# A change to a kernel

A Trainium2 kernel in Tile. Each change is traced through the code before it is run; then its result is given, and at the end why.

## The inputs

From the reference program:

~~~python
D_MODEL = 1024
BATCH = 1
SEQ = 256
DEPTH = 2
GRID_W = 64
CTX_LEN = 256
HEAD_DIM = 64
ROPE_BASE = 10000.0
RMS_EPS = 1e-6
QBLOCK = 128
NEG_INF = -1e30
N_MOD = 6
NA_HEADS = 8
NA_KR = 8
NA_KC = 16
SWA_HEADS = 8
SWA_KV_HEADS = 2
SWA_GROUP = SWA_HEADS // SWA_KV_HEADS
SWA_WINDOW = 128
MLA_HEADS = 8
MLA_Q_RANK = 256
MLA_KV_RANK = 128
MLA_NOPE = 64
MLA_ROPE = 32
MLA_V = 64
DIFF_HEADS = 4
DIFF_QK = 64
DIFF_V = 2 * DIFF_QK
PEER_HEADS = 8
PEER_NKEYS = 128
PEER_EXPERTS = PEER_NKEYS * PEER_NKEYS
PEER_DQ = 256
PEER_TOPK = 16
PEER_TBLOCK = 128
AB_SPLITS = (NA_HEADS * HEAD_DIM,) * 3 + (SWA_HEADS * HEAD_DIM, SWA_KV_HEADS * HEAD_DIM, SWA_KV_HEADS * HEAD_DIM)
AB_IN = sum(AB_SPLITS)
CD_SPLITS = (MLA_Q_RANK, MLA_KV_RANK, MLA_ROPE, DIFF_HEADS * 2 * DIFF_QK, DIFF_HEADS * 2 * DIFF_QK, DIFF_HEADS * DIFF_V)
CD_IN = sum(CD_SPLITS)
MIX_WIDTH = NA_HEADS * HEAD_DIM + SWA_HEADS * HEAD_DIM
kernel_name = 'hybrid_prefix_na_swa_mla_diff_peer'
def setup_inputs(seed: int = 0) -> dict:
    key = jax.random.key(seed)
    ks = iter(jax.random.split(key, 32))
    n_even = (DEPTH + 1) // 2
    n_odd = DEPTH // 2
    def normal(shape, scale):
        return jax.random.normal(next(ks), shape, jnp.float32) * scale
    def gain(shape):
        return 1.0 + 0.02 * jax.random.normal(next(ks), shape, jnp.float32)
    D = D_MODEL
    return {
        'x': normal((BATCH, SEQ, D), 1.0),
        'c': normal((BATCH, D), 1.0),
        'ctx': normal((BATCH, CTX_LEN, D), 1.0),
        'c_ctx': normal((D,), 1.0),
        'ada_w': normal((DEPTH, D, N_MOD * D), 0.5 * D ** -0.5),
        'ada_b': normal((DEPTH, N_MOD * D), 0.02),
        'norm1_g': gain((DEPTH, D)),
        'norm2_g': gain((DEPTH, D)),
        'w_out': normal((DEPTH, MIX_WIDTH, D), MIX_WIDTH ** -0.5),
        'peer_wq': normal((DEPTH, D, PEER_HEADS * PEER_DQ), D ** -0.5),
        'peer_keys': normal((DEPTH, 2, PEER_NKEYS, PEER_DQ // 2), (PEER_DQ // 2) ** -0.5),
        'peer_u': normal((DEPTH, PEER_EXPERTS, D), D ** -0.5),
        'peer_v': normal((DEPTH, PEER_EXPERTS, D), PEER_HEADS ** -0.5),
        'ab_w_in': normal((n_even, D, AB_IN), D ** -0.5),
        'na_rpb': normal((n_even, NA_HEADS, 2 * NA_KR - 1, 2 * NA_KC - 1), 0.2),
        'swa_sink': normal((n_even, SWA_HEADS), 0.5),
        'cd_w_in': normal((n_odd, D, CD_IN), D ** -0.5),
        'mla_q_norm_g': gain((n_odd, MLA_Q_RANK)),
        'mla_w_uq': normal((n_odd, MLA_Q_RANK, MLA_HEADS * (MLA_NOPE + MLA_ROPE)), MLA_Q_RANK ** -0.5),
        'mla_kv_norm_g': gain((n_odd, MLA_KV_RANK)),
        'mla_w_ukv': normal((n_odd, MLA_KV_RANK, MLA_HEADS * (MLA_NOPE + MLA_V)), MLA_KV_RANK ** -0.5),
        'diff_lambda': normal((n_odd, 4, DIFF_QK), 0.1),
        'diff_subln_g': gain((n_odd, DIFF_V)),
        'final_norm_g': gain((D,)),
    }
def setup_inputs(seed=0):
    import zlib
    import numpy as np
    out = dict(_drawn_inputs(seed))
    spreads = {}
    factors = {'norm1_g': 8.0,
     'norm2_g': 4.332,
     'na_rpb': 8.0,
     'swa_sink': 8.0,
     'mla_q_norm_g': 8.0,
     'mla_kv_norm_g': 8.0,
     'diff_subln_g': 8.0,
     'final_norm_g': 2.903}
    for name, (base, spread) in spreads.items():
        noise = np.random.default_rng([zlib.crc32(name.encode()), seed]).standard_normal(out[name].shape)
        drawn = base * np.exp(spread * noise) if base else spread * noise
        out[name] = jnp.asarray(drawn.astype(out[name].dtype))
    for name, factor in factors.items():
        out[name] = (out[name] * factor).astype(out[name].dtype)
    return out
~~~

## The kernel

This version passes the check below. Parts that the changes do not touch are left out, as marked.

~~~python
import math
from contextlib import ExitStack
import numpy as np
import concourse.bass as bass
import concourse.tile as tile
from concourse import mybir
from concourse._compat import with_exitstack
F = mybir.dt.float32
R = mybir.dt.float32r
H = mybir.dt.float16
I32 = mybir.dt.int32
U32 = mybir.dt.uint32
AF = mybir.ActivationFunctionType
OP = mybir.AluOpType
AX = mybir.AxisListType
PSUM = bass.MemoryType.PSUM
DRAM = bass.MemoryType.DRAM
D = 1024
NCH = 128
EPS = 1e-6
NEG = -1e30
FMIN = -3e38
LAM_INIT = 0.8 - 0.6 * math.exp(-0.3)
MLA_SCALE = 96 ** -0.5
LAG = (25, 40)
LATE = 12
RW = 3
ADA_LOAD = 4
EARLY = (1, 1)
AGRP = (2,)
YLAG = (3, 3)
ADA_WAIT = 2
GPIPE = 2
FSTEP = 2
GSCALE = 16384.0
TAIL = (4, 5)
RSTEP = 4
U_AHEAD = (1, 2)
CAND = ((0, 1, 16, 0), (1, 3, 8, 16), (4, 4, 4, 40), (8, 8, 1, 56))
CAND_LO = (0, 16, 24, 32, 40, 44, 48, 52, 56, 57, 58, 59, 60, 61, 62, 63)
PK = {}
# ... lines 42 to 46 left out
PK_W = _o
CK = {}
# ... lines 49 to 52 left out
CK_W = _o
M_BUFS = {
# ... lines 55 to 57 left out
W_BUFS = {"rt": 8, "ijgt": 1, "gl": 1, "stage": 2, "a2": 2}
MAIN = {"v": 3, "vs": 4, "g": 2, "w2": 3}
GAT = {"gr": 6, "hn": 1, "ga": 1, "idx": 1, "ix": 3}
WB = (5, 6)
M_PS = {"s2": 2, "b": 4}
P_PS = {"b": 8}
class Phase:
    def __init__(self, tc, name, bufs, space=None):
        self.stack, self.bufs = ExitStack(), bufs
        kw = {} if space is None else {"space": space}
        self.pool = self.stack.enter_context(tc.tile_pool(name=name, bufs=1, reuse_waits="tile", **kw))
    def t(self, tag, shape, dtype=F, name=None):
        return self.pool.tile(list(shape), dtype, name=name or tag, tag=tag, bufs=self.bufs[tag])
    def close(self):
        self.stack.close()
class Kernel:
    def __init__(self, ctx, tc, A, out, dbg=None):
        self.tc, self.nc, self.A, self.out, self.dbg = tc, tc.nc, A, out, dbg or {}
        self.cp = ctx.enter_context(tc.tile_pool(name="consts", bufs=1))
        self.hp = ctx.enter_context(tc.tile_pool(name="hpool", bufs=2))
        self.wp = ctx.enter_context(tc.tile_pool(name="wpool", bufs=1))
        self.dp = ctx.enter_context(tc.tile_pool(name="dram", bufs=1, space=DRAM))
    def const(self, shape, dtype=F, name="c"):
        return self.cp.tile(shape, dtype, name=name, tag=name, bufs=1)
    def small(self, shape, name):
        return self.cp.tile(shape, F, name=name, tag="small", bufs=32)
    def wraw_t(self):
        return self.wp.tile([128, 1024], F, name="w", tag="w", bufs=WB[0])
    def wsp_t(self):
        return self.wp.tile([128, 1024], R, name="ws", tag="ws", bufs=WB[1])
    def hpair(self):
        return (self.hp.tile([128, 8, 512], R, name="hh", tag="H"), self.hp.tile([128, 8, 512], R, name="hl", tag="H"))
    def ps(self, shape=(128, 512)):
        return self.pq.t("b", shape, name="p")
    def show(self, name, ap, dst=None):
        if name in self.dbg:
            d = self.dbg[name]
            self.nc.sync.dma_start(dst(d) if dst else d, ap)
    def pk(self, n):
        o, w = PK[n]
        return self.pkt[:, o:o + w]
    def ck(self, n):
        o, w = CK[n]
        return self.ckt[:, o:o + w]
    def start_weights(self):
        A = self.A
        q = []
        for v in (0, 1):
            q += self.ada_specs(0, v)
        q += [(("win", b), A["ab_in"][b], 1024, True) for b in range(14)]
        q += [(("av", b), A["ab_v"][b], 1024, True) for b in range(4)]
        for v in (2, 3, 4):
            q += self.ada_specs(0, v)
        q += [(("wout0", b), A["w_out"][0, b], 1024, True) for b in range(8)]
        q += self.ada_specs(0, 5)
        q += [(("wq0", b), A["wq"][0, b], 1024, True) for b in range(16)]
        for v in (0, 1):
            q += self.ada_specs(1, v)
        self.w1_at = len(q)
        q += self.ada_specs(1, 2)
        q += [(("ckv", b), A["cd_ckv"][b], 768, True) for b in range(4)]
        q += [(("cdin", b), A["cd_in"][b], 1024, True) for b in range(9)]
        q += [(("dv", b), A["cd_v"][b], 1024, True) for b in range(4)]
        q += [(("uq", 0), A["uq_n"], 1024, True), (("uq", 1), A["uq_r"], 512, True), (("ukv", 0), A["ukv"], 1024, True)]
        for v in (3, 4):
            q += self.ada_specs(1, v)
        q += [(("wout1", b), A["w_out"][1, b], 1024, True) for b in range(8)]
        q += self.ada_specs(1, 5)
        q += [(("wq1", b), A["wq"][1, b], 1024, True) for b in range(16)]
        self.wq_, self.wl, self.wsp, self.wt = q, 0, 0, 0
        self.wraw, self.whi = {}, {}
        self.w_end = self.w1_at
    def ada_specs(self, l, v):
        return [(("ada", l, b), self.A["ada_w"][l, b], 1024, False) for b in range(8 * v, 8 * v + 8)]
    def w_load(self, upto):
        while self.wl < min(upto, self.w_end):
            key, ap, w, split = self.wq_[self.wl]
            t = self.wraw_t()
            self.nc.sync.dma_start(t[:, :w], ap)
            self.wraw[self.wl] = t
            self.wl += 1
    def split(self, raw, hi, lo):
        self.nc.scalar.copy(hi, raw)
        self.nc.vector.tensor_tensor(lo, raw, hi.bitcast(F), op=OP.subtract)
    def w_split(self, upto):
        while self.wsp < min(upto, self.w_end):
            key, ap, w, split = self.wq_[self.wsp]
            if split:
                t = self.wraw.pop(self.wsp)
                h, o = self.wsp_t(), self.wsp_t()
                self.split(t[:, :w], h[:, :w], o[:, :w])
                self.whi[self.wsp] = (h, o)
            self.wsp += 1
    def take(self, key, load=4, split=1):
        i = self.wt
        assert self.wq_[i][0] == key, (self.wq_[i][0], key)
        self.w_load(i + 1 + load)
        self.w_split(i + 1 + split)
        self.wt += 1
        return self.whi.pop(i) if i in self.whi else self.wraw.pop(i)
    def mm3(self, out, lh, ll, rh, rl, start, stop):
        m = self.nc.tensor.matmul
        m(out, lh, rh, start=start, stop=False)
        m(out, lh, rl, start=False, stop=False)
        m(out, ll, rh, start=False, stop=stop)
    def proj_t(self, key, hh, hl, c=512, **kw):
        wh, wl = self.take(key, **kw)
        p = self.ps()
        for k in range(8):
            b = slice(k * 128, (k + 1) * 128)
            self.mm3(p[:, :c], wh[:, b], wl[:, b], hh[:, k, :c], hl[:, k, :c], k == 0, k == 7)
        return p
    def proj_n(self, name, hh, hl, width, nt=4):
        ps = [self.ps() for _ in range(nt)]
        for b in range(4):
            wh, wl = self.take((name, b))
            for q in range(2):
                c = slice(q * width, (q + 1) * width)
                for t in range(nt):
                    tt = slice(t * 128, (t + 1) * 128)
                    self.mm3(ps[t][:, :width], hh[:, 2 * b + q, tt], hl[:, 2 * b + q, tt],
                             wh[:, c], wl[:, c], b == 0 and q == 0, b == 3 and q == 1)
        return ps
    def transpose(self, out, x):
        self.nc.tensor.transpose(out, x, self.ck("ident"))
    def ada(self, l, v, pool):
        nc = self.nc
        gate = v in (2, 5)
        if not gate:
            o = self.mod[l, v] = self.const([128, 8, 2], name=f"mod{l}{v}")
        for half in range(2):
            n = 2 * v + half
            cols = slice(n * 512, n * 512 + 512)
            bt = pool.t("a2", [128, 512], name="bt")
            nc.gpsimd.memset(bt, 0.0)
            nc.sync.dma_start(bt[0:2, :], self.A["ada_b"][l, cols].partition_broadcast(2))
            rt = pool.t("a2", [128, 512], name="ar")
            p = self.ps()
            for b in range(4):
                w = self.take(("ada", l, 4 * n + b), load=ADA_LOAD)
                for q in range(2):
                    for j in range(4):
                        k = 2 * j + q
                        nc.tensor.matmul(p[32 * j:32 * j + 32, b * 128:(b + 1) * 128], self.cs[:, k, :],
                                         w[:, k * 128:(k + 1) * 128], start=(q == 0), stop=(q == 1),
                                         tile_position=(0, 32 * j))
                if b % 2:
                    yield
            nc.vector.tensor_tensor(rt, p, bt, op=OP.add)
            for _ in range(ADA_WAIT):
                yield
            if gate:
                for s in range(2 if l == 0 else 1):
                    g = pool.t("a2", [128, 512], name="gbo")
                    p = self.ps()
                    nc.tensor.matmul(p, self.ck("selb")[:, s * 128:(s + 1) * 128], rt, start=True, stop=True)
                    nc.scalar.copy(g, p)
                    nc.sync.dma_start(self.gb[l, v // 3, s][:, half * 512:half * 512 + 512], g)
                    yield
                continue
            p = self.ps([128, 8])
            for k in range(4):
                nc.tensor.matmul(p[:, 2 * k:2 * k + 2], rt[:, k * 128:(k + 1) * 128], self.ck("sel"),
                                 start=True, stop=True)
            oh = o[:, half * 4:half * 4 + 4, :]
            ph = p.rearrange("p (k s) -> p k s", s=2)
            if v in (0, 3):
                nc.vector.tensor_copy(oh, ph)
            else:
                g = self.pk("n%d_%d" % (1 if v == 1 else 2, l))[:, half * 4:half * 4 + 4]
                nc.vector.scalar_tensor_tensor(oh, ph, 1.0, g[:, :, None].to_broadcast([128, 4, 2]), op0=OP.add,
                                               op1=OP.mult)
            yield
    def rstd(self, ss, n, width):
        nc = self.nc
        m = self.small([128, n], "rsm")
        nc.vector.tensor_scalar(m, ss, 1.0 / width, EPS, op0=OP.mult, op1=OP.add)
        o = self.small([128, n], "rso")
        nc.gpsimd.tensor_tensor(o, m, self.mhalf[:, :n], op=OP.pow)
        return o
    def norm_mod(self, xs, l, vsh, vsc, filler=()):
        nc = self.nc
        T = len(xs)
        xn = []
        for t, x in enumerate(xs):
            ss = self.small([128, 1], "ss")
            n = self.m.t("q4", [128, 1024], name="xn")
            nc.scalar.activation(n, x, AF.Square, accum_out=ss)
            rs = self.rstd(ss, 1, D)
            nc.vector.tensor_scalar(n, x, rs, None, op0=OP.mult)
            xn.append(n)
        for _ in filler:
            pass
        hh, hl = self.hpair()
        sh, sc = self.mod[l, vsh], self.mod[l, vsc]
        for k in range(8):
            p = self.ps()
            for t in range(T):
                self.transpose(p[:, t * 128:(t + 1) * 128], xn[t][:, k * 128:(k + 1) * 128])
            fu = self.m.t("h2", [128, 512], name="fu")
            for s in range(T // 2):
                c = slice(s * 256, s * 256 + 256)
                nc.scalar.activation(hh[:, k, c], p[:, c], AF.Identity, bias=sh[:, k, s:s + 1],
                                     scale=sc[:, k, s:s + 1])
                nc.vector.tensor_scalar(fu[:, c], p[:, c], sc[:, k, s:s + 1], sh[:, k, s:s + 1],
                                        op0=OP.mult, op1=OP.add)
            c = slice(0, T * 128)
            nc.vector.tensor_tensor(hl[:, k, c], fu[:, c], hh[:, k, c].bitcast(F), op=OP.subtract)
        return hh, hl
    def rope(self, x, p, perm, cos, sin, n):
        self.nc.scalar.copy(x[:, :n], p[:, :n])
        self.rope_end()
        self.roping = (x, perm, cos, sin)
    def rope_end(self):
        nc = self.nc
        if self.roping is None:
            return
        x, perm, cos, sin = self.roping
        self.roping = None
        p2 = self.ps([128, 256])
        nc.tensor.matmul(p2, perm, x[:, :256], start=True, stop=True)
        t = self.m.t("h2", [128, 256], name="rt")
        nc.vector.tensor_tensor(t, p2, sin, op=OP.mult)
        nc.vector.tensor_tensor(x[:, :256], x[:, :256], cos, op=OP.mult)
        nc.vector.tensor_tensor(x[:, :256], x[:, :256], t, op=OP.add)
    def out_proj(self, l, yh, yl, src, T):
        nc = self.nc
        gs, xs = [], []
        for t in range(T):
            x = self.m.t("q4", [128, 1024], name="x")
            nc.sync.dma_start(x, src[t])
            xs.append(x)
        for s in range(T // 2):
            g = self.m.t("g4", [128, 1024], name="gb")
            nc.sync.dma_start(g, self.gb[l, 0, s])
            gs.append(g)
        for half in range(2):
            c = slice(half * 512, half * 512 + 512)
            ps = [self.ps() for _ in range(T)]
            for b in range(4):
                wh, wl = self.take(("wout%d" % l, half * 4 + b))
                for q in range(2):
                    wc = slice(q * 512, q * 512 + 512)
                    for t in range(T):
                        tt = slice(t * 128, (t + 1) * 128)
                        self.mm3(ps[t], yh[:, 2 * b + q, tt], yl[:, 2 * b + q, tt], wh[:, wc],
                                 wl[:, wc], b == 0 and q == 0, b == 3 and q == 1)
            for t in range(T):
                tmp = self.m.t("h2", [128, 512], name="yt")
                nc.vector.tensor_tensor(tmp, ps[t], gs[t // 2][:, c], op=OP.mult)
                nc.vector.tensor_tensor(xs[t][:, c], xs[t][:, c], tmp, op=OP.add)
        return xs
    def probs1(self, P, S, scale, sink=None, bias=None):
        nc = self.nc
        mx = self.small([128, 2], "mx")
        if bias is not None:
            for s in range(2):
                nc.vector.tensor_tensor_reduce(P[:, s], S[:, s], bias[s], 1.0, FMIN, OP.add, OP.max, mx[:, s:s + 1])
            src = P
        else:
            nc.vector.tensor_reduce(mx, S, axis=AX.X, op=OP.max)
            src = S
        nm = self.small([128, 2], "nm")
        nc.vector.tensor_scalar(nm, mx, -scale, None, op0=OP.mult)
        if sink is not None:
            nc.vector.tensor_tensor(nm, nm, sink, op=OP.min)
        sm = self.small([128, 4], "sm")
        for s in range(2):
            nc.scalar.activation(P[:, s], src[:, s], AF.Exp, bias=nm[:, s:s + 1], scale=scale,
                                 accum_out=sm[:, s:s + 1])
        if sink is not None:
            d = self.small([128, 2], "dsk")
            nc.vector.tensor_tensor(d, nm, sink, op=OP.subtract)
            nc.scalar.activation(sm[:, 2:4], d, AF.Exp)
        return sm
    def probs2(self, sm, sink):
        nc = self.nc
        if sink is not None:
            nc.vector.tensor_tensor(sm[:, 0:2], sm[:, 0:2], sm[:, 2:4], op=OP.add)
        rc = self.small([128, 2], "rc")
        nc.vector.reciprocal(rc, sm[:, 0:2])
        return rc
    def flip(self, x, nk, eng):
        p = self.ps([128, nk, 128])
        for k in range(nk):
            self.transpose(p[:, k, :], x[:, k * 128:(k + 1) * 128])
        t = self.m.t("PT", [128, nk, 128])
        if eng:
            self.nc.vector.tensor_copy(t, p)
        else:
            self.nc.scalar.copy(t, p)
        return t
    def mixer0(self, xs):
        nc = self.nc
        A = self.A
        hh, hl = self.norm_mod(xs, 0, 0, 1)
        self.show("h0", hh.bitcast(F))
        rp = self.m.t("rp", [128, 4, 256])
        nc.sync.dma_start(rp, A["rope"])
        mask = self.m.t("mask", [128, 2, 512])
        nc.sync.dma_start(mask, A["swamask"])
        qk = []
        for b in range(13):
            if b % 2 == 0:
                pair = self.m.t("q4", [128, 2, 512], name="qk")
            p = self.proj_t(("win", b), hh, hl)
            x = pair[:, b % 2, :]
            if b >= 8:
                self.rope(x, p, self.ck("r64"), rp[:, 0, :], rp[:, 1, :], 512)
            else:
                nc.scalar.copy(x, p)
            qk.append(x)
        p = self.proj_t(("win", 13), hh, hl)
        bvt = self.m.t("h2", [128, 512], name="bvt")
        nc.scalar.copy(bvt, p)
# ... lines 373 to 382 left out
        def fill():
            for v in (2, 3, 4):
                yield from self.ada(0, v, self.m)
        filler = fill()
        def unit_s(kind, c, qs, ctx):
            qT = qk[c] if kind == "a" else qk[8 + c]
            kT = qk[4 + c] if kind == "a" else qk[12]
            k0 = 256 if ctx else 0
            S = self.pq.t("s2", [128, 2, 512])
            for s in range(2):
                nc.tensor.matmul(S[:, s, k0:512], qT[64 * s:64 * s + 64, qs * 128:qs * 128 + 128],
                                 kT[64 * s:64 * s + 64, k0:512], start=True, stop=True, tile_position=(64 * s, 0))
            return S[:, :, k0:512]
        def unit_p(kind, c, qs, ctx, S):
            P = self.m.t("P", [128, 2, 512])[:, :, :256 if ctx else 512]
# ... lines 398 to 408 left out
        def unit_n(kind, c, qs, ctx, P, sm, sink):
            rc = self.probs2(sm, sink)
            for s in range(2):
                nc.vector.tensor_scalar(P[:, s], P[:, s], rc[:, s:s + 1], None, op0=OP.mult)
            return P
        def unit_y(kind, c, qs, ctx, P):
            nk = 2 if ctx else 4
            y = self.ps([128, 128])
            PT = [self.flip(P[:, s], nk, s) for s in range(2)]
# ... lines 418 to 430 left out
        S, P, N = {}, {}, {}
        for i in range(n + YLAG[0]):
            if i < n:
                S[i] = unit_s(*units[i])
            next(filler, None)
            if 0 <= i - 1 < n:
                P[i - 1] = unit_p(*units[i - 1], S.pop(i - 1))
            if 0 <= i - 2 < n:
                N[i - 2] = unit_n(*units[i - 2], *P.pop(i - 2))
            if 0 <= i - YLAG[0] < n:
                unit_y(*units[i - YLAG[0]], N.pop(i - YLAG[0]))
        for _ in filler:
            pass
        return self.out_proj(0, yh, yl, A["x"], 4)
    def mixer1(self, xs):
        nc = self.nc
        A = self.A
        hh, hl = self.norm_mod(xs, 1, 0, 1, self.ada(1, 2, self.m))
        rp = self.m.t("rp", [128, 4, 256])
        nc.sync.dma_start(rp, A["rope"])
        lam = self.lam
        r64 = (self.ck("r64"), rp[:, 0, :], rp[:, 1, :])
        r32 = (self.ck("r32"), rp[:, 2, :], rp[:, 3, :])
        ckv = self.proj_n("ckv", hh, hl, 384)
        nat = []
        for t in range(4):
            x = self.m.t("h2", [128, 384], name="nat")
            p = ckv[t]
            j = self.m.t("h2", [128, 384], name="j")
            ss = self.small([128, 2], "css")
            if t < 2:
                nc.scalar.activation(j[:, :256], p[:, :256], AF.Square, accum_out=ss[:, 0:1])
                rq = self.rstd(ss[:, 0:1], 1, 256)
                nc.vector.tensor_scalar(x[:, :256], p[:, :256], rq, None, op0=OP.mult)
            nc.scalar.activation(j[:, 256:], p[:, 256:384], AF.Square, accum_out=ss[:, 1:2])
            rk = self.rstd(ss[:, 1:2], 1, 128)
            nc.vector.tensor_scalar(x[:, 256:], p[:, 256:384], rk, None, op0=OP.mult)
            nat.append(x)
        qnh = self.m.t("h2", [128, 2, 256], R, name="qnh")
        qnl = self.m.t("h2", [128, 2, 256], R, name="qnl")
        kvh = self.m.t("h2", [128, 512], R, name="kvh")
        kvl = self.m.t("h2", [128, 512], R, name="kvl")
        qf = self.m.t("h2", [128, 2, 256], name="qf")
        kf = self.m.t("h2", [128, 512], name="kf")
        p = self.ps([128, 2, 256])
        for k in range(2):
# ... lines 477 to 484 left out
        for t in range(4):
            self.transpose(p[:, t * 128:(t + 1) * 128], nat[t][:, 256:])
        g = self.pk("kvn")
        nc.scalar.activation(kvh, p, AF.Copy, scale=g)
        nc.vector.tensor_scalar(kf, p, g, None, op0=OP.mult)
        nc.vector.tensor_tensor(kvl, kf, kvh.bitcast(F), op=OP.subtract)
        kr = self.m.t("h2", [128, 512], name="kr")
        self.rope(kr, self.proj_t(("cdin", 0), hh, hl), *r32, 512)
        dq, dk = [], []
        for b in range(4):
            if b % 2 == 0:
                pair = self.m.t("h2", [128, 2, 256], name="dqp")
            x = pair[:, b % 2, :]
            self.rope(x, self.proj_t(("cdin", 1 + b), hh, hl, c=256), *r64, 256)
            dq.append(x)
        for b in range(4):
            if b % 2 == 0:
                pair = self.m.t("q4", [128, 2, 512], name="dkp")
            x = pair[:, b % 2, :]
            self.rope(x, self.proj_t(("cdin", 5 + b), hh, hl), *r64, 512)
            dk.append(x)
        dv = [self.m.t("q4", [128, 2, 512], name="dv") for _ in range(2)]
        for t, p in enumerate(self.proj_n("dv", hh, hl, 512)):
            self.rope_end()
            nc.scalar.copy(dv[t // 2][:, t % 2, :], p)
        wh, wl = self.take(("uq", 0))
# ... lines 511 to 521 left out
        wh, wl = self.take(("uq", 1))
# ... lines 523 to 532 left out
        wh, wl = self.take(("ukv", 0))
        kn = []
        for b in range(4):
            if b % 2 == 0:
                pair = self.m.t("q4", [128, 2, 512], name="knp")
            p = self.ps()
            c = slice(b * 128, b * 128 + 128)
            self.mm3(p, wh[:, c], wl[:, c], kvh, kvl, True, True)
            nc.scalar.copy(pair[:, b % 2, :], p)
            self.rope_end()
            kn.append(pair[:, b % 2, :])
        vv = [self.m.t("q4", [128, 2, 512], name="vv") for _ in range(2)]
        for t in range(4):
            p = self.ps()
            tt = slice(t * 128, t * 128 + 128)
            self.mm3(p, kvh[:, tt], kvl[:, tt], wh[:, 512:], wl[:, 512:], True, True)
            nc.scalar.copy(vv[t // 2][:, t % 2, :], p)
        yh, yl = self.hpair()
        def fill():
            for v in (3, 4):
                yield from self.ada(1, v, self.m)
        filler = fill()
        def unit_s(kind, c, qs):
            S = self.pq.t("s2", [128, 2, 512])
            q = slice(qs * 128, qs * 128 + 128)
            for s in range(2):
                h = slice(64 * s, 64 * s + 64)
                a, b = (qn, kn) if kind == "c" else (dq, dk)
                nc.tensor.matmul(S[:, s, :], a[c][h, q], b[c][h, :], start=True, stop=kind == "d",
                                 tile_position=(64 * s, 0))
            if kind == "c":
                for s in range(2):
                    hd = 2 * c + s
                    b = 32 * (hd % 4)
                    nc.tensor.matmul(S[:, s, :], qr[hd // 4][b:b + 32, q], kr[b:b + 32, :], start=False, stop=True,
                                     tile_position=(b, 0))
            return S
        def unit_p(kind, c, qs, S):
            P = self.m.t("P", [128, 2, 512])
            return P, self.probs1(P, S, MLA_SCALE if kind == "c" else 0.125)
        def unit_n(kind, c, qs, P, sm):
            rc = self.probs2(sm, None)
            nc.vector.tensor_scalar(P[:, 0], P[:, 0], rc[:, 0:1], None, op0=OP.mult)
            if kind == "c":
                nc.vector.tensor_scalar(P[:, 1], P[:, 1], rc[:, 1:2], None, op0=OP.mult)
                return [P[:, 0], P[:, 1]]
            nc.vector.tensor_tensor(rc[:, 1:2], rc[:, 1:2], self.nlam, op=OP.mult)
            nc.vector.scalar_tensor_tensor(P[:, 0], P[:, 1], rc[:, 1:2], P[:, 0], op0=OP.mult, op1=OP.add)
            return [P[:, 0]]
        def unit_y(kind, c, qs, P):
            PT = [self.flip(x, 4, i) for i, x in enumerate(P)]
# ... lines 584 to 610 left out
        S, P, N = {}, {}, {}
# ... lines 612 to 622 left out
        for _ in filler:
# ... lines 624 to 637 left out
    def route_scores(self, l, T, nd, hh, hl):
        nc = self.nc
        kt = self.wn.t("rt", [128, 2, 128], name="kt")
        nc.sync.dma_start(kt, self.A["keys"][l])
        sv = [self.wn.t("rt", [128, 2, 2, 16, 16], name="sv") for _ in range(nd)]
        sd = self.dp.tile([128, 16, 128], F, name="sd") if T > nd else None
        qs = {}
        c = T * 128
        ready = {}
        def project(b):
            p = self.proj_t(("wq%d" % l, b), hh, hl, c=c)
            q = self.wn.t("rt", [128, 512], name="q")
            nc.scalar.copy(q[:, :c], p[:, :c])
            qs[b] = q
        def scores(b):
            q = qs.pop(b)
            p = self.ps([128, 4, 128])
            for t in range(T):
                nc.tensor.matmul(p[:, t, :], q[:, t * 128:(t + 1) * 128], kt[:, b % 2, :], start=True, stop=True)
            s = self.wn.t("rt", [128, 2, 4, 128], name="sc")
            nc.scalar.copy(s[:, 0, :T, :], p[:, :T, :])
            if T > nd:
                nc.sync.dma_start(sd[:, b, :], s[:, 0, nd, :])
            ready[b] = s
        def top(b):
            s = ready.pop(b)
            self.top16([x[:, 0, 0, b, :] for x in sv], [x[:, 0, 1, b, :].bitcast(U32) for x in sv],
                       [s[:, 0, t, :] for t in range(nd)], [s[:, 1, t, :] for t in range(nd)])
        routes = [self.route(x, lambda n, s, d=F: self.wn.t("rt", s, d, name=n)) for x in sv]
        for b in range(18):
            if b == 10:
                for r in routes[:EARLY[l]]:
                    next(r)
            if b < 16:
                project(b)
            if 0 <= b - 1 < 16:
                scores(b - 1)
            if 0 <= b - 2 < 16:
                top(b - 2)
        return routes, sd
# ... lines 678 to 741 left out
    def gates(self, go, ti, G):
# ... lines 743 to 753 left out
        def bc(w, c):
            return t[:, w, c:c + 8].rearrange("p (g c) -> p g c", c=2)[:, :, None, :].to_broadcast(og)
# ... lines 756 to 772 left out
        def product():
            n, oh, og_ = pend.pop(0)
            part, q = n // 4, n % 4
            if q == 0:
                stages[part] = self.wn.t("stage", [128, 128, 32])
            stage = stages[part]
            for half in range(2):
                p = self.ps([128, 4, 128])
                for k in range(4):
                    for w in range(2):
                        g, b = half * 2 + k // 2, k % 2
                        nc.tensor.matmul(p[:, k, :], oh[:, 0, g, :, b], og_[:, w, g, :, b], start=(w == 0),
                                         stop=(w == 1))
                c4 = q * 8 + half * 4
                nc.scalar.activation(stage[:, :, c4:c4 + 4].rearrange("p i t -> p t i"), p, AF.Copy,
                                     scale=1.0 / GSCALE)
            if q == 3:
                for c in range(2):
                    nc.sync.dma_start(G[16 * c:16 * c + 16, :, 4 * ti + part, :, :].rearrange("c p i t -> p c (i t)"),
                                      stage[:, 64 * c:64 * c + 64, :].rearrange("p (c i) t -> p c (i t)", i=4))
        for n in range(16 + GPIPE):
            if n < 16:
                build(n)
            yield
            if n >= GPIPE:
                product()
            yield
    def peer(self, l, xs, hh, hl, nd):
        nc = self.nc
        A = self.A
        T = len(xs)
        TD = nd * 128
        lag = LAG[l]
        c = slice(0, TD)
        self.xd = self.dp.tile([4, 128, 1024], F, name="xd%d" % l)
        for t in range(T):
            nc.sync.dma_start(self.xd[t], xs[t])
        self.m.close()
        self.pq.close()
        self.pq = Phase(self.tc, "pp%d" % l, P_PS, PSUM)
        rg = Phase(self.tc, "ring%d" % l, {"ring": lag + 2})
        self.wn = Phase(self.tc, "win%d" % l, W_BUFS)
        routes, sd = self.route_scores(l, T, nd, hh, hl)
        G = self.dp.tile([32, 128, 4 * nd, 4, 32], F, name="G%d" % l)
        self.rt = []
        ustr, usp, useen, vstr, gstr, ring = {}, {}, set(), {}, {}, {}
        def load_u(i):
            if i < NCH and i not in useen:
                useen.add(i)
                ustr[i] = self.wraw_t()
                nc.sync.dma_start(ustr[i], A["uT"][l, i].rearrange("p k e -> p (k e)"))
        def split_u(i):
            if i < NCH and i not in usp:
                h, o = self.wsp_t(), self.wsp_t()
                self.split(ustr.pop(i), h, o)
                usp[i] = (h, o)
        def achunk(i):
# ... lines 830 to 835 left out
            for k in range(8):
                b = slice(k * 128, (k + 1) * 128)
                self.mm3(p[:, c], uh[:, b], ul[:, b], hh[:, k, c], hl[:, k, c], k == 0, k == 7)
            ring[i] = rg.t("ring", [128, TD])
            nc.scalar.activation(ring[i], p[:, c], AF.Gelu)
        def prologue():
            for _ in routes[0]:
                yield RW
            for t in range(nd):
                nxt = routes[t + 1] if t + 1 < nd else None
                for n, _ in enumerate(self.gates(self.rt[t], t, G)):
                    yield 1
                    if nxt and n % RSTEP == RSTEP - 1 and next(nxt, True) is None:
                        yield RW
                if nxt:
                    for _ in nxt:
                        yield RW
        def fill():
            if l == 0:
                for v in (0, 1):
                    yield from self.ada(1, v, self.wn)
        filler = fill()
        i = 0
        tot = (6 * nd - EARLY[l]) * RW + nd * (32 + 2 * GPIPE)
        done = 0
        for n, w in enumerate(prologue()):
            done += w
            if n % FSTEP == 0:
                next(filler, None)
            while i < lag and i * tot < done * (lag - TAIL[l]):
                achunk(i)
                i += 1
        while i < lag:
            achunk(i)
            i += 1
        for _ in filler:
            pass
        self.wn.close()
        mn = Phase(self.tc, "main%d" % l, {**MAIN, **(GAT if T > nd else {})})
# ... lines 875 to 889 left out
            def al(n, s, d=F):
                return mn.t("gr", s, d, name=n)
# ... lines 892 to 906 left out
        def gather(n0, n1, after=None):
# ... lines 908 to 930 left out
        def load_v(i):
            if i < NCH:
                vstr[i] = mn.t("v", [128, 1024])
                nc.sync.dma_start(vstr[i], A["v"][l, i * 128:(i + 1) * 128, :])
        def split_v(i):
            if i < NCH:
                h, o = mn.t("vs", [128, 1024], R), mn.t("vs", [128, 1024], R)
                self.split(vstr[i], h, o)
                vstr[i] = (h, o)
        def load_g(i):
            if i < 32:
                gstr[i] = mn.t("g", [128, 4 * nd, 4, 32])
                nc.sync.dma_start(gstr[i], G[i])
# ... lines 944 to 957 left out
        def fchunk(i):
            vh, vl = vstr.pop(i)
            w = wts.pop(i)
            for t in range(nd):
                wh, wl = w[:, 0, t * 128:(t + 1) * 128], w[:, 1, t * 128:(t + 1) * 128]
                for half in range(2):
                    b = slice(half * 512, half * 512 + 512)
                    self.mm3(fps[t][half], wh, wl, vh[:, b], vl[:, b], i == 0, i == NCH - 1)
        NGB = 5
        lt = late() if T > nd else None
        def pace(j):
            def at(i):
                return i + min(i, NCH - lag)
            return min(256, -(-256 * (at(j + 1) - at(LATE)) // (at(NCH - 3) - at(LATE))))
# ... lines 972 to 977 left out
        for j in range(NCH):
# ... lines 979 to 991 left out
            fchunk(j)
        mn.close()
        rg.close()
        return [fps[t] if t < nd else [acc[:, 0:512], acc[:, 512:1024]] for t in range(T)]
    def residual(self, l, f):
        nc = self.nc
        T = len(f)
        self.m = Phase(self.tc, "mix%d" % (l + 1), M_BUFS[1])
        xs = []
        for t in range(T):
            x = self.m.t("q4", [128, 1024], name="x")
            nc.sync.dma_start(x, self.xd[t])
            xs.append(x)
        gs = []
        for s in range((T + 1) // 2):
            g = self.m.t("g4", [128, 1024], name="gb")
            nc.sync.dma_start(g, self.gb[l, 1, s])
            gs.append(g)
        for t in range(T):
            for half in range(2):
                b = slice(half * 512, half * 512 + 512)
                tmp = self.m.t("h2", [128, 512], name="ft")
                nc.vector.tensor_tensor(tmp, f[t][half], gs[t // 2][:, b], op=OP.mult)
                nc.vector.tensor_tensor(xs[t][:, b], xs[t][:, b], tmp, op=OP.add)
            if l == 0:
                nc.sync.dma_start(self.xd[t], xs[t])
        self.pq.close()
        self.pq = Phase(self.tc, "pm%d" % (l + 1), M_PS, PSUM)
        return xs
    def run(self):
        nc = self.nc
        A = self.A
        self.mod = {}
        self.roping = None
        self.gb = self.dp.tile([2, 2, 2, 128, 1024], F, name="gb")
        self.pkt = self.const([128, PK_W], name="pk")
        self.m = Phase(self.tc, "mix0", M_BUFS[0])
        self.pq = Phase(self.tc, "pm0", M_PS, PSUM)
        nc.sync.dma_start(self.pkt, A["pk"])
        self.start_weights()
        xs = []
        for t in range(4):
            x = self.m.t("q4", [128, 1024], name="x")
            nc.sync.dma_start(x, A["x"][t])
            xs.append(x)
        self.ckt = self.const([128, CK_W], name="ck")
        nc.sync.dma_start(self.ckt, A["ck"])
        self.w_load(5)
        self.cs = self.const([128, 8, 32], name="cs")
        nc.vector.memset(self.cs, 0.0)
        nc.scalar.activation(self.cs[:, :, 0:2], self.pk("c").rearrange("p (k s) -> p k s", s=2), AF.Silu)
        self.mhalf = self.const([128, 8], name="mhalf")
        nc.vector.memset(self.mhalf, -0.5)
# ... lines 1045 to 1058 left out
        nc.vector.tensor_tensor(lv, la[:, 0::2], la[:, 1::2], op=OP.mult)
        on = self.m.t("h2", [128, 128], name="on")
        nc.vector.memset(on, 1.0)
        p = self.ps([128, 2])
        nc.tensor.matmul(p, on, lv, start=True, stop=True)
        le = self.const([128, 2], name="le")
        nc.scalar.activation(le, p, AF.Exp)
        self.lam = self.const([128, 1], name="lamv")
        nc.vector.tensor_tensor(self.lam, le[:, 0:1], le[:, 1:2], op=OP.subtract)
        self.nlam = self.const([128, 1], name="nlam")
        nc.vector.tensor_scalar(self.nlam, self.lam, LAM_INIT, -1.0, op0=OP.add, op1=OP.mult)
        self.subg = self.const([128, 1], name="subg")
        nc.vector.tensor_scalar(self.subg, self.pk("sub"), 1.0 - LAM_INIT, None, op0=OP.mult)
        for v in (0, 1):
            for _ in self.ada(0, v, self.m):
                pass
        xs = self.mixer0(xs)
        for t in range(4):
            self.show("x10", xs[t], lambda d: d[t])
        hh, hl = self.norm_mod(xs, 0, 3, 4, self.ada(0, 5, self.m))
        f = self.peer(0, xs, hh, hl, 3)
        xs = self.residual(0, f)
        for t in range(4):
            self.show("x20", xs[t], lambda d: d[t])
        self.w_end = len(self.wq_)
        xs = self.mixer1(xs)
        for t in range(2):
            self.show("x11", xs[t], lambda d: d[t])
        hh, hl = self.norm_mod(xs, 1, 3, 4, self.ada(1, 5, self.m))
        f = self.peer(1, xs, hh, hl, 2)
        xs = self.residual(1, f)
        fg = self.m.t("q4", [128, 1024], name="fg")
        nc.sync.dma_start(fg, A["fg"].partition_broadcast(128))
        for t in range(2):
            ss = self.small([128, 1], "fss")
            o = self.m.t("q4", [128, 1024], name="o")
            nc.scalar.activation(o, xs[t], AF.Square, accum_out=ss)
            rs = self.rstd(ss, 1, D)
            nc.vector.scalar_tensor_tensor(o, xs[t], rs, fg, op0=OP.mult, op1=OP.mult)
            nc.sync.dma_start(self.out[t], o)
        self.pq.close()
        self.m.close()
@with_exitstack
def trunk(ctx: ExitStack, tc: tile.TileContext, A, out, dbg=None):
    Kernel(ctx, tc, A, out, dbg).run()
def rope_table(dim):
    half = dim // 4
    t = np.arange(256)
    freq = np.float32(10000.0) ** (-np.arange(half, dtype=np.float32) / np.float32(half))
    c, s = [], []
    for pos in (t // 64, t % 64):
        ang = pos.astype(np.float32)[None, :] * freq.astype(np.float32)[:, None]
        for _ in range(2):
            c.append(np.cos(ang.astype(np.float32)))
            s.append(np.sin(ang.astype(np.float32)))
    return np.concatenate(c, 0).astype(np.float32), np.concatenate(s, 0).astype(np.float32)
def rope_perm(dim):
    q = dim // 4
    m = np.zeros((128, 128), np.float32)
    for base in range(0, 128, 2 * q):
        for k in range(q):
            m[base + q + k, base + k] = -1.0
            m[base + k, base + q + k] = 1.0
    return m
def col_blocks(w):
    k, n = w.shape
    return np.ascontiguousarray(w.reshape(8, 128, n // 128, 128).transpose(2, 1, 0, 3)).reshape(n // 128, 128, 1024)
def row_pairs(w):
    k, n = w.shape
    return np.ascontiguousarray(w.reshape(4, 2, 128, n).transpose(0, 2, 1, 3)).reshape(4, 128, 2 * n)
def layout(x, c, ctx, c_ctx, ada_w, ada_b, norm1_g, norm2_g, w_out, peer_wq, peer_keys, peer_u, peer_v,
# ... lines 1130 to 1136 left out
    def put(n, a):
        o, w = PK[n]
        pk[:a.shape[0], o:o + w] = a
# ... lines 1140 to 1150 left out
    def putc(n, a):
        o, w = CK[n]
        ck[:, o:o + w] = a
# ... lines 1154 to 1164 left out
    z["rope"] = np.stack([np.tile(c64, (2, 1)), np.tile(s64, (2, 1)), np.tile(c32, (4, 1)), np.tile(s32, (4, 1))], 1)
# ... lines 1166 to 1187 left out
    z["cd_in"] = col_blocks(np.concatenate([np.tile(w[:, 384:416], (1, 4)), w[:, 416:1440]], 1))
# ... lines 1189 to 1208 left out
def kernel(**inputs):
# ... lines 1210 to 1213 left out
    arrays, A = {}, {}
    for n, a in z.items():
        arrays["in_" + n] = a
        A[n] = nc.dram_tensor("in_" + n, a.shape, F, kind="ExternalInput").ap()
    out = nc.dram_tensor("out", (2, 128, D), F, kind="ExternalOutput").ap()
# ... lines 1219 to 1223 left out
~~~

## The check

Each version is built for the chip and then run in the instruction-level simulator with its race detector on. The run must end, and the outputs must be finite and agree with the reference within bounds. A version can fail by a data race, a semaphore race, a deadlock, NaN or inf, wrong values, a read of memory that it has not written, or a refusal by the build. The simulator fills memory that was never written with NaN and refuses most reads of bytes that still belong to an earlier tile. Tile gives a tile its slot at its first write; tiles of one tag take their slots in the order in which the code first writes them, while other ready work may be reordered; a deadlock over slots is found when the kernel is built.

## Change 1, to the kernel above

~~~diff
--- before.py
+++ after.py
@@ -26,7 +26,9 @@
 LATE = 12
 RW = 3
 ADA_LOAD = 4
+AV1 = 2
 EARLY = (1, 1)
+KLAG = 1
 AGRP = (2,)
 YLAG = (3, 3)
 ADA_WAIT = 2
@@ -109,20 +111,19 @@
         for v in (2, 3, 4):
             q += self.ada_specs(0, v)
         q += [(("wout0", b), A["w_out"][0, b], 1024, True) for b in range(8)]
+        q += [(("wq0", b), A["wq"][0, b], 1024, True) for b in range(16)]
         q += self.ada_specs(0, 5)
-        q += [(("wq0", b), A["wq"][0, b], 1024, True) for b in range(16)]
-        for v in (0, 1):
+        for v in range(AV1):
             q += self.ada_specs(1, v)
         self.w1_at = len(q)
-        q += self.ada_specs(1, 2)
+        q += [(("cdin", 0), A["cd_in"][0], 1024, True)]
         q += [(("ckv", b), A["cd_ckv"][b], 768, True) for b in range(4)]
-        q += [(("cdin", b), A["cd_in"][b], 1024, True) for b in range(9)]
+        q += [(("cdin", b), A["cd_in"][b], 1024, True) for b in range(1, 9)]
         q += [(("dv", b), A["cd_v"][b], 1024, True) for b in range(4)]
         q += [(("uq", 0), A["uq_n"], 1024, True), (("uq", 1), A["uq_r"], 512, True), (("ukv", 0), A["ukv"], 1024, True)]
-        for v in (3, 4):
+        for v in range(AV1, 6):
             q += self.ada_specs(1, v)
         q += [(("wout1", b), A["w_out"][1, b], 1024, True) for b in range(8)]
-        q += self.ada_specs(1, 5)
         q += [(("wq1", b), A["wq"][1, b], 1024, True) for b in range(16)]
         self.wq_, self.wl, self.wsp, self.wt = q, 0, 0, 0
         self.wraw, self.whi = {}, {}
@@ -161,6 +162,8 @@
         m(out, lh, rl, start=False, stop=False)
         m(out, ll, rh, start=False, stop=stop)
     def proj_t(self, key, hh, hl, c=512, **kw):
+        if key in self.pre:
+            return self.pre.pop(key)
         wh, wl = self.take(key, **kw)
         p = self.ps()
         for k in range(8):
@@ -235,34 +238,50 @@
         o = self.small([128, n], "rso")
         nc.gpsimd.tensor_tensor(o, m, self.mhalf[:, :n], op=OP.pow)
         return o
-    def norm_mod(self, xs, l, vsh, vsc, filler=()):
+    def squares(self, x, half, ss):
+        j = self.m.t("h2", [128, 512], name="sq")
+        self.nc.scalar.activation(j, x[:, half * 512:half * 512 + 512], AF.Square, accum_out=ss[:, half:half + 1])
+    def rstd2(self, ss):
+        s = self.small([128, 1], "ss1")
+        self.nc.vector.tensor_tensor(s, ss[:, 0:1], ss[:, 1:2], op=OP.add)
+        return self.rstd(s, 1, D)
+    def norm_mod(self, xs, sq, l, vsh, vsc, keys):
         nc = self.nc
         T = len(xs)
+        c = slice(0, T * 128)
         xn = []
-        for t, x in enumerate(xs):
-            ss = self.small([128, 1], "ss")
+        for x, ss in zip(xs, sq):
             n = self.m.t("q4", [128, 1024], name="xn")
-            nc.scalar.activation(n, x, AF.Square, accum_out=ss)
-            rs = self.rstd(ss, 1, D)
+            rs = self.rstd2(ss)
             nc.vector.tensor_scalar(n, x, rs, None, op0=OP.mult)
             xn.append(n)
-        for _ in filler:
-            pass
         hh, hl = self.hpair()
         sh, sc = self.mod[l, vsh], self.mod[l, vsc]
+        ws = []
+        for key in keys:
+            ws.append(self.take(key))
+        ps = [self.ps() for _ in keys]
+        def project(k):
+            b = slice(k * 128, (k + 1) * 128)
+            for (wh, wl), p in zip(ws, ps):
+                self.mm3(p[:, c], wh[:, b], wl[:, b], hh[:, k, c], hl[:, k, c], k == 0, k == 7)
         for k in range(8):
             p = self.ps()
             for t in range(T):
                 self.transpose(p[:, t * 128:(t + 1) * 128], xn[t][:, k * 128:(k + 1) * 128])
             fu = self.m.t("h2", [128, 512], name="fu")
             for s in range(T // 2):
-                c = slice(s * 256, s * 256 + 256)
-                nc.scalar.activation(hh[:, k, c], p[:, c], AF.Identity, bias=sh[:, k, s:s + 1],
+                cs = slice(s * 256, s * 256 + 256)
+                nc.scalar.activation(hh[:, k, cs], p[:, cs], AF.Identity, bias=sh[:, k, s:s + 1],
                                      scale=sc[:, k, s:s + 1])
-                nc.vector.tensor_scalar(fu[:, c], p[:, c], sc[:, k, s:s + 1], sh[:, k, s:s + 1],
+                nc.vector.tensor_scalar(fu[:, cs], p[:, cs], sc[:, k, s:s + 1], sh[:, k, s:s + 1],
                                         op0=OP.mult, op1=OP.add)
-            c = slice(0, T * 128)
             nc.vector.tensor_tensor(hl[:, k, c], fu[:, c], hh[:, k, c].bitcast(F), op=OP.subtract)
+            if k >= KLAG:
+                project(k - KLAG)
+        for k in range(8 - KLAG, 8):
+            project(k)
+        self.pre = dict(zip(keys, ps))
         return hh, hl
     def rope(self, x, p, perm, cos, sin, n):
         self.nc.scalar.copy(x[:, :n], p[:, :n])
@@ -283,6 +302,7 @@
     def out_proj(self, l, yh, yl, src, T):
         nc = self.nc
         gs, xs = [], []
+        sq = [self.small([128, 2], "sq") for _ in range(T)]
         for t in range(T):
             x = self.m.t("q4", [128, 1024], name="x")
             nc.sync.dma_start(x, src[t])
@@ -306,7 +326,8 @@
                 tmp = self.m.t("h2", [128, 512], name="yt")
                 nc.vector.tensor_tensor(tmp, ps[t], gs[t // 2][:, c], op=OP.mult)
                 nc.vector.tensor_tensor(xs[t][:, c], xs[t][:, c], tmp, op=OP.add)
-        return xs
+                self.squares(xs[t], half, sq[t])
+        return xs, sq
     def probs1(self, P, S, scale, sink=None, bias=None):
         nc = self.nc
         mx = self.small([128, 2], "mx")
@@ -347,10 +368,10 @@
         else:
             self.nc.scalar.copy(t, p)
         return t
-    def mixer0(self, xs):
+    def mixer0(self, xs, sq):
         nc = self.nc
         A = self.A
-        hh, hl = self.norm_mod(xs, 0, 0, 1)
+        hh, hl = self.norm_mod(xs, sq, 0, 0, 1, [("win", 0), ("win", 1)])
         self.show("h0", hh.bitcast(F))
         rp = self.m.t("rp", [128, 4, 256])
         nc.sync.dma_start(rp, A["rope"])
@@ -442,10 +463,10 @@
         for _ in filler:
             pass
         return self.out_proj(0, yh, yl, A["x"], 4)
-    def mixer1(self, xs):
+    def mixer1(self, xs, sq):
         nc = self.nc
         A = self.A
-        hh, hl = self.norm_mod(xs, 1, 0, 1, self.ada(1, 2, self.m))
+        hh, hl = self.norm_mod(xs, sq, 1, 0, 1, [("cdin", 0)])
         rp = self.m.t("rp", [128, 4, 256])
         nc.sync.dma_start(rp, A["rope"])
         lam = self.lam
@@ -549,7 +570,7 @@
             nc.scalar.copy(vv[t // 2][:, t % 2, :], p)
         yh, yl = self.hpair()
         def fill():
-            for v in (3, 4):
+            for v in range(AV1, 6):
                 yield from self.ada(1, v, self.m)
         filler = fill()
         def unit_s(kind, c, qs):
@@ -797,7 +818,7 @@
             if n >= GPIPE:
                 product()
             yield
-    def peer(self, l, xs, hh, hl, nd):
+    def peer(self, l, xs, sq, nd):
         nc = self.nc
         A = self.A
         T = len(xs)
@@ -807,9 +828,10 @@
         self.xd = self.dp.tile([4, 128, 1024], F, name="xd%d" % l)
         for t in range(T):
             nc.sync.dma_start(self.xd[t], xs[t])
-        self.m.close()
         self.pq.close()
         self.pq = Phase(self.tc, "pp%d" % l, P_PS, PSUM)
+        hh, hl = self.norm_mod(xs, sq, l, 3, 4, [("wq%d" % l, 0), ("wq%d" % l, 1)])
+        self.m.close()
         rg = Phase(self.tc, "ring%d" % l, {"ring": lag + 2})
         self.wn = Phase(self.tc, "win%d" % l, W_BUFS)
         routes, sd = self.route_scores(l, T, nd, hh, hl)
@@ -852,7 +874,8 @@
                         yield RW
         def fill():
             if l == 0:
-                for v in (0, 1):
+                yield from self.ada(0, 5, self.wn)
+                for v in range(AV1):
                     yield from self.ada(1, v, self.wn)
         filler = fill()
         i = 0
@@ -996,6 +1019,7 @@
     def residual(self, l, f):
         nc = self.nc
         T = len(f)
+        sq = [self.small([128, 2], "sq") for _ in range(T)]
         self.m = Phase(self.tc, "mix%d" % (l + 1), M_BUFS[1])
         xs = []
         for t in range(T):
@@ -1013,16 +1037,17 @@
                 tmp = self.m.t("h2", [128, 512], name="ft")
                 nc.vector.tensor_tensor(tmp, f[t][half], gs[t // 2][:, b], op=OP.mult)
                 nc.vector.tensor_tensor(xs[t][:, b], xs[t][:, b], tmp, op=OP.add)
+                self.squares(xs[t], half, sq[t])
             if l == 0:
                 nc.sync.dma_start(self.xd[t], xs[t])
         self.pq.close()
         self.pq = Phase(self.tc, "pm%d" % (l + 1), M_PS, PSUM)
-        return xs
+        return xs, sq
     def run(self):
         nc = self.nc
         A = self.A
         self.mod = {}
-        self.roping = None
+        self.roping, self.pre = None, {}
         self.gb = self.dp.tile([2, 2, 2, 128, 1024], F, name="gb")
         self.pkt = self.const([128, PK_W], name="pk")
         self.m = Phase(self.tc, "mix0", M_BUFS[0])
@@ -1072,28 +1097,29 @@
         for v in (0, 1):
             for _ in self.ada(0, v, self.m):
                 pass
-        xs = self.mixer0(xs)
+        sq = []
+        for x in xs:
+            sq.append(self.small([128, 2], "sq"))
+            for half in range(2):
+                self.squares(x, half, sq[-1])
+        xs, sq = self.mixer0(xs, sq)
         for t in range(4):
             self.show("x10", xs[t], lambda d: d[t])
-        hh, hl = self.norm_mod(xs, 0, 3, 4, self.ada(0, 5, self.m))
-        f = self.peer(0, xs, hh, hl, 3)
-        xs = self.residual(0, f)
+        f = self.peer(0, xs, sq, 3)
+        xs, sq = self.residual(0, f)
         for t in range(4):
             self.show("x20", xs[t], lambda d: d[t])
         self.w_end = len(self.wq_)
-        xs = self.mixer1(xs)
+        xs, sq = self.mixer1(xs, sq)
         for t in range(2):
             self.show("x11", xs[t], lambda d: d[t])
-        hh, hl = self.norm_mod(xs, 1, 3, 4, self.ada(1, 5, self.m))
-        f = self.peer(1, xs, hh, hl, 2)
-        xs = self.residual(1, f)
+        f = self.peer(1, xs, sq, 2)
+        xs, sq = self.residual(1, f)
         fg = self.m.t("q4", [128, 1024], name="fg")
         nc.sync.dma_start(fg, A["fg"].partition_broadcast(128))
         for t in range(2):
-            ss = self.small([128, 1], "fss")
             o = self.m.t("q4", [128, 1024], name="o")
-            nc.scalar.activation(o, xs[t], AF.Square, accum_out=ss)
-            rs = self.rstd(ss, 1, D)
+            rs = self.rstd2(sq[t])
             nc.vector.scalar_tensor_tensor(o, xs[t], rs, fg, op0=OP.mult, op1=OP.mult)
             nc.sync.dma_start(self.out[t], o)
         self.pq.close()
~~~

### Trace

1. The diff, hunk by hunk.
- Constants: `AV1 = 2`, `KLAG = 1`.
- `start_weights`: `wq0` moves before `ada(0,5)`; `cdin 0` moves before `ckv`; `ada(1,2..5)` form one run after `ukv`.
- `proj_t`: returns a PSUM tile from `self.pre` when the key is there.
- `squares`, `rstd2`: half-row squares into an "h2" tile, sums into a [128,2] "small" tile.
- `norm_mod`: takes `keys`, allocates one "b" tile per key, projects one k behind the transposes, and leaves the tiles in `self.pre`.
- `out_proj`, `residual`: call `squares` and return `sq`.
- `mixer0`: keys win 0 and 1. `mixer1`: key cdin 0, and its fill covers v 2..5.
- `peer`: reopens `pq`, runs `norm_mod` with wq 0 and 1, then closes `self.m`; its fill adds `ada(0,5)` on `self.wn`.
- `run`: initial `sq`, new signatures, and the final norm through `rstd2`.

2. Does the order of takes match the queue?
- `take` asserts `self.wq_[i][0] == key`. The printed takes are ada(0,0), ada(0,1), win 0 and 1 in `norm_mod`, then win 2..13.
- The av takes sit in left-out lines. ada(0,2..4) come from the fill, drained before `out_proj`, then wout0 0..7.
- In `peer`, wq0 0 and 1 come first, then 2..15 from `project`, since b = 0 and 1 hit `self.pre`. The fill then takes ada(0,5), ada(1,0), ada(1,1), and `w1_at` is reached.
- Layer 1: cdin 0, ckv 0..3, cdin 1..8 (0 is popped from `pre`), dv, uq, ukv, ada(1,2..5), wout1, wq1. Every printed take agrees with the new list.

3. Are the `mod` and `gb` entries written before they are read?
- `mod[0,3]` and `mod[0,4]` come from mixer0's fill, before peer 0. `mod[1,0]` and `mod[1,1]` come from peer 0's fill, before mixer1.
- `gb[0,1,s]` is now written during peer 0 and read in `residual(0)`. `gb[1,0,0]` is written by mixer1's fill, whose drain `for _ in filler:` is printed ahead of the lines holding its tail. Both writers precede their readers.

4. Does `ada(0,5)` fit "a2": 2 in `W_BUFS`?
- Per half the first writes are bt, rt, g for s=0, g for s=1. The sum `rt = p + bt` ends bt, so g0 takes that slot.
- The selb matmul for s=1 is rt's last reader and comes before g1's write, so rt's slot comes free. g0 also ends with its DMA.
- No more than two are needed at once, and this gate path does not stall.

5. The weight slots in `norm_mod` with two keys.
- `take` with split=1 splits i and i+1; the second take splits i+2. That is three pairs, six "ws" tiles, against `WB[1]` = 6.
- The two keyed pairs end at `project(7)` and depend only on hh, hl and their PSUM tiles. The third pair is prefetch. No tile beyond six is wanted first.

6. PSUM in mixer0 and in `peer`.
- `M_PS` gives "b": 4. The order of first writes is p(k=0), p(k=1), then ps[0] and ps[1] in `project(0)`, then p(k=2) and onward. Two held tiles leave two slots rotating for p.
- In mixer0 the loop consumes win 0 and 1 first: b=0 and b=1 copy them into qk, freeing both slots before anything needs four.
- In `peer`, `P_PS` gives eight, and `project(0)` and `project(1)` consume the two at once. These close.

7. New operands.
- `accum_out=ss[:, half:half + 1]` writes [128,1] fp32 in SBUF, and both columns are written before `rstd2` adds them. "small" tiles share 32 slots that already hold a [128,4] one, so they do not grow.
- `xn` is now first written by VectorE, with `rs` from the GpSimd `pow`, all in SBUF. Per the Trainium skill's PSUM page, GpSimd cannot access PSUM; none of its operands is there.

8. PSUM in mixer1: when is the cdin 0 tile freed?
- `residual` opens "pm1" with `M_PS`, so "b" has four slots.
- `norm_mod(xs, sq, 1, 0, 1, [("cdin", 0)])` accumulates cdin 0 into one tile C, kept in `self.pre`. The transposes' p tiles end.
- The next user is `ckv = self.proj_n("ckv", hh, hl, 384)`, with `ps = [self.ps() for _ in range(nt)]` and nt=4. At b=0, q=0 ps[0], ps[1] and ps[2] take the three free slots. ps[3] is refused while C lives.
- C's only reader is `self.rope(kr, self.proj_t(("cdin", 0), hh, hl), *r32, 512)`, whose `scalar.copy` comes after all the ckv processing.

9. Can ps[0] finish without ps[3] and give up its slot?
- It needs ckv blocks 0..3. Each block's pair is read by the matmuls of all four t, so a pair stays held until t=3 has used it.
- "ws" has six tiles: ckv 0, ckv 1 and ckv 2 fill it, once cdin 0's pair is released after `project(7)`. The pair of ckv 3 needs ckv 0's tiles back, and t=3 of block 0 needs ps[3]'s slot.
- So ps[0] to ps[2] never reach `b == 3 and q == 1`. Their readers, the Square activations and the nat scalings, cannot run.

10. Could the scheduler hoist C's copy ahead of ckv?
- Its destination `kr` is an "h2" tile. Earlier "h2" tiles in code order include nat x, j, qnh, qnl, kvh, kvl, qf and kf.
- Their first writes read the ckv PSUM tiles directly or through nat: `nc.scalar.activation(j[:, 256:], p[:, 256:384], ...)` is one. Since tiles of a tag are first written in code order, kr's write must follow them.
- The cycle closes: ps[3] waits for C; C waits for the copy into kr; kr waits for nat and j; those wait for complete ckv accumulators; these wait for ckv 3's weights; those wait for ps[3]. No data-dependent reordering breaks it.

11. The remaining places.
- In layer 1's `peer`, the two wq1 tiles sit in eight banks and are consumed first. mixer1's longer fill uses the gate and non-gate paths that `self.m` already serves.
- `self.m.close()` now follows `norm_mod`, whose outputs hh and hl live in `hpool`. Nothing there is met earlier.

12. Weighing. Steps 2 to 7 find no refusal at tracing. The cycle of steps 8 to 10 needs no timing: one held "b" tile plus four simultaneous accumulators against four slots, with six weight tiles ruling out serial completion. The forecast is that the build's slot scheduling finds a deadlock at the ckv projection of mixer1.

Verdict before the run: it deadlocks (chance of passing: 4 in 100).

### Result

The version deadlocked.

~~~text
DeadlockException: Deadlock detected!
Tile p_16052 (needed by I-16068, InstMatmult from kernel.py::161) is waiting for a slot of tag 'b' of pool 'pm1' (bufs=4); all of that tag's slots are held by p_15934, p_16049, p_16050, p_16051.
Tile ws_16115 (needed by I-16117, InstTensorCopy from kernel.py::141) is waiting for a slot of tag 'ws' (without tag= or offset=, a tile's tag is its name) of pool 'wpool' (bufs=6); all of that tag's slots are held by ws_15930, ws_15931, ws_16055, ws_16056, ws_16085, ws_16086.
Tile w_16248 (needed by I-16249, InstDMACopy from kernel.py::137) is waiting for a slot of tag 'w' (without tag= or offset=, a tile's tag is its name) of pool 'wpool' (bufs=5); all of that tag's slots are held by w_15924, w_16053, w_16083, w_16113, w_16143.
If the tiles on a line above must be live at the same time, raise bufs= for their tag or give some of them another tag.
  line 1245, in kernel: with tile.TileContext(nc) as tc:
~~~

## Trying a fix

Steps 8 to 10 found it: p_16052 is ps[3] of ckv, refused in pm1's four "b" slots because p_15934, the cdin 0 tile, stays unread. The ws and w lines follow. The copy into kr must precede ckv; more "b" slots would exceed eight banks.

~~~diff
--- before.py
+++ after.py
@@ -473,4 +473,6 @@
         r64 = (self.ck("r64"), rp[:, 0, :], rp[:, 1, :])
         r32 = (self.ck("r32"), rp[:, 2, :], rp[:, 3, :])
+        kr = self.m.t("h2", [128, 512], name="kr")
+        self.rope(kr, self.proj_t(("cdin", 0), hh, hl), *r32, 512)
         ckv = self.proj_n("ckv", hh, hl, 384)
         nat = []
@@ -510,6 +512,4 @@
         nc.vector.tensor_scalar(kf, p, g, None, op0=OP.mult)
         nc.vector.tensor_tensor(kvl, kf, kvh.bitcast(F), op=OP.subtract)
-        kr = self.m.t("h2", [128, 512], name="kr")
-        self.rope(kr, self.proj_t(("cdin", 0), hh, hl), *r32, 512)
         dq, dk = [], []
         for b in range(4):
~~~

The copy into kr now frees the cdin 0 tile before ckv needs four "b" slots. Its key is popped from self.pre, so the order of takes stands. The new risk is kr's longer life in "h2": with four nat tiles, qnh, qnl and qf it likely makes eight, no more than the later rope of dq holds. A fault further on, in peer or the longer fill, could still have been hidden. Chance of passing: 83 in 100.

The patched version passed the check.

The run confirms that reading cdin 0's tile into `kr` before ckv removes the deadlock, and that no later fault was hidden; the patched version was not run on a chip. The patch cures the fault and keeps the early projection, giving up only an "h2" slot during ckv. "must precede ckv" is too strong: dropping the key would also avoid the fifth tile, but undo that part of the change. The count of eight "h2" tiles guessed at left-out lines.

## Why change 1 failed

The deciding rule is that tiles of one tag are first written in the order in which the code writes them; the section on the check states it. It keeps the only reader of the held tile, a copy into an "h2" tile, behind "h2" tiles that need finished ckv sums. The original kernel projected cdin 0 after ckv, so no fifth tile was held.

On a chip. The build stops while the instructions are being ordered, so no program exists and nothing reaches a chip.

The trace in hindsight. The forecast was right. Steps 8 to 10 decided it and hold: the message bears out their slots, and the result settles step 10's doubt whether the copy into `kr` could be hoisted.

Step 2 rests on left-out lines for the av takes. The deadlock is raised at the `with tile.TileContext(nc) as tc:` line, where the scheduling is done after all the code has been traced, so the assertions in `take` had already passed. The build stopped before the fill of step 11 could be run; the patched version, which leaves that part alone, passed the check.

To carry over. When a projection is moved early and its PSUM tile is kept for later, count it with the tiles of each group allocated before its reader that must be live at once. Then check whether that reader's own destination tag forces it behind the group.
